# Retention and convolution mixing layer followed by a gated feed-forward layer

A Trainium2 kernel in raw Bass, and a series of changes to it. Each change is traced through the code, then its result is given.

PE, ACT, DVE, Pool and SP each run their own instruction stream, and only semaphores order one stream against another. A loop over eight 128-token tiles computes the retention output and the layer norm of the convolution, with its intermediates in fixed PSUM banks. From tile 6 on, PE interleaves `out_job`, the output projection: each job accumulates `three_pass` products of high and low parts in bank `out_bank(i)`, and `wo_evac(i)` on ACT copies the bank to `mixT`. Output weights pass through four slots: SP loads them, `w_split_hi` on ACT and `w_split_lo` on DVE split them, and `s_wlo` releases the job. `s_wojob` counts finished jobs, and `s_wo` counts evacuations above an offset of `CREDIT_AB`.

## The inputs

The reference program's inputs, by name, type and shape:

~~~text
x_prompt: float32 [1, 1024, 1024]
x_sample: float32 [8, 1, 1024]
state_ret: float32 [1, 8, 4, 128, 128]
state_conv: float32 [1, 8, 30, 512]
meta_tokens: float32 [16, 1024]
norm_mix_pre: float32 [1, 1024]
norm_mix_post: float32 [1, 1024]
norm_ffn_pre: float32 [1, 1024]
norm_ffn_post: float32 [1, 1024]
w_in: float32 [1, 1024, 3072]
conv_w: float32 [1, 31, 512]
conv_b: float32 [1, 512]
conv_ln_g: float32 [1, 512]
conv_ln_b: float32 [1, 512]
w_out: float32 [1, 1024, 1024]
w_ffn_in: float32 [1, 1024, 5632]
w_ffn_out: float32 [1, 2816, 1024]
~~~

## The kernel

This version passes the check below. Parts that the changes do not touch are left out, as marked.

~~~python
from contextlib import ExitStack
import concourse.bass as bass
from concourse import mybir
ALU = mybir.AluOpType
ACT = mybir.ActivationFunctionType
AX_X = mybir.AxisListType.X
F32 = mybir.dt.float32
F32R = mybir.dt.float32r
P = 128
D = 1024
SEQ = 1024
META = 16
NS = 8
H = 4
DH = 128
RW = H * DH
CC = D - RW
CT = CC // P
CW = 31
DFF = 2816
KT = D // P
EPS = 1e-6
PAST = 8192
ROPE_BASE = 10000.0
T_IN = META + SEQ + NS
T_OUT = SEQ + NS
TILES = SEQ // P
IN_CHUNKS = [(0, 350), (350, 350), (700, T_IN - 700)]
OC = T_OUT // 3
OUT_CHUNKS = [(i * OC, OC) for i in range(3)]
UPAD = CW - 1
UCOLS = UPAD + T_IN
NG = DFF // (2 * P)
SLOTS = 4
FRAW = 3
FSLOTS = 6
N_IN = 24
N_OUT = 8
TAPS = (CT - 1) * CW
OUT_TILES = [(i * P, P) for i in range(TILES)] + [(SEQ, NS)]
MIX_STEPS = [((12, 13, 14, 15, 16), ()), ((17,), ()), ((18, 19, 20), ()), ((21,), ()), ((22,), ()), ((23,), ()),
             ((), ((0, 0),)), ((), ((0, 1),)), ((), ((1, 0),)), ((), ((1, 1),)), ((), ((2, 0), (2, 1)))]
DVE_ADDS = (4, 6, 8)
PAIRS = [(0, 2), (2, 4), (4, 6), (6, TILES)]
LEADS = 2
C_DECEND, C_DECMETA, C_EPS = 128, 132, 136
N_TAB = 140
def gammas():
    return [1.0 - 2.0 ** (-5.0 - h) for h in range(H)]
def build(nc, x_prompt, x_sample, state_ret, state_conv, meta, n_mix_pre, n_mix_post, n_ffn_pre,
          n_ffn_post, w_in, conv_w, conv_b, ln_g, ln_b, w_out, w_ffn_in, w_ffn_out,
          tab, tab_mask, tab_rope,
          y_prompt, y_sample, ret_prompt, conv_prompt, ret_sample, conv_sample):
    ctx = ExitStack()
    with ctx:
        def at(name, shape, off, dt=F32):
            return nc.alloc_sbuf_tensor_at(name, shape, dt, offset=off)
        def sem(name):
            return ctx.enter_context(nc.semaphore(name))
        A = (nc.sbuf_base + 31) // 32 * 32
        half_in, half_out = KT * T_IN * 4, KT * T_OUT * 4
        B = A + 2 * half_in
        C = B + 2 * half_in
        CTAIL = C + SLOTS * 4096 + SLOTS * 8192
        DD = C + SLOTS * 4096 + FSLOTS * 8192
# ... lines 66 to 98 left out
        R = at("R", [P, 2, H, DH], CTAIL + 2048)
        ST = at("ST", [P, 2, H, P], CTAIL + 6144)
# ... lines 101 to 104 left out
        sconv = at("sconv", [4 * (CW - 1), 2, CC], CTAIL + 6144)
        sprod = at("sprod", [P, CT, NS, CW - 1], CTAIL + 10240)
        cwrows = at("cwrows", [CW + 3, CC], CTAIL + 14080)
        tapp = at("tapp", [P, 2, SEQ], CTAIL + 6144)
# ... lines 109 to 112 left out
        sq3 = at("sq3", [P, D], C + FRAW * 4096)
        u = at("u", [P, CT, UCOLS], DD)
        cacc = at("cacc", [P, 2, SEQ], DD + CT * UCOLS * 4)
        yn = at("yn", [P, 2, CC], DD + CT * UCOLS * 4)
        sg = at("sg", [P, 2, OC], DD + 5 * 4096)
        small = DD + CT * UCOLS * 4 + 2 * SEQ * 4
        t_sm = at("t_sm", [P, N_TAB], small)
        cw = at("cw", [P, CT, CW + 3], small + 608)
        ys = at("ys", [P, CT, NS], small + 1152)
        ysc = at("ysc", [P, CT, NS], small + 1280)
        st = at("st", [P, 160], small + 1408)
        nhalf = at("nhalf", [P, H], small + 2048)
# ... lines 125 to 130 left out
        ps = ctx.enter_context(nc.psum_tensor("ps", [P, 8, 512], F32))
# ... lines 132 to 140 left out
        s_job = sem("in_job_done")
        s_ab, s_t1, s_vg = sem("ab_evacuated"), sem("qk_times_cos"), sem("vg_evacuated")
        s_sg, s_glu, s_sw, s_rot = sem("sigmoid_done"), sem("glu_done"), sem("qk_swapped"), sem("qk_rotated")
        s_sws = sem("swapped_times_sin")
        s_tap, s_ptap, s_pprod = sem("conv_tap_done"), sem("tile0_tap_summed"), sem("tile0_tap_product")
        s_ysd = sem("sample_conv_done")
        s_smT, s_smc, s_vs, s_vm, s_km = (sem(n) for n in (
            "small_rows_transposed", "conv_rows_copied", "v_sample_done", "v_meta_done", "k_meta_done"))
        s_vTt, s_S, s_vtok, s_ktok, s_st, s_O, s_kv, s_R, s_sq, s_red, s_ovar, s_orstd, s_on, s_oT, s_ret, s_rhi, s_rlo = (
            sem(n) for n in ("v_transposed", "scores_done", "v_tok_done", "k_tok_done", "scores_masked", "o_done",
                             "kv_done", "R_done", "o_squared", "o_sumsq", "o_var", "o_rstd", "o_normed",
# ... lines 152 to 154 left out
        s_rp, s_cpout, s_csout = sem("ret_prompt_out"), sem("conv_prompt_out"), sem("conv_sample_out")
        s_yT, s_bn, s_bna, s_lvar, s_lrstd, s_nm, s_yn, s_ynT, s_cs, s_chi, s_clo = (sem(n) for n in (
            "y_transposed", "bn_stats_done", "bn_aggr_done", "ln_var", "ln_rstd", "ln_shift", "y_normed",
            "yn_transposed", "conv_out", "conv_hi", "conv_lo"))
        s_rsout = [sem(f"ret_sample_out{i}") for i in range(H)]
        s_state = [sem(f"state_in{i}") for i in range(H)]
        s_os, s_osc, s_osT, s_ossq, s_osvar, s_osr, s_osn, s_osb, s_osg, s_oshi, s_oslo = (
            sem(n) for n in ("os_done", "os_copied",
                             "os_transposed", "os_sumsq", "os_var", "os_rstd", "os_normed", "os_back", "os_gated",
                             "os_hi", "os_lo"))
        s_wojob, s_wo = sem("out_job_done"), sem("out_evacuated")
        s_gains = sem("gains_in")
        s_h_in = [sem(f"h_in{t}") for t in range(9)]
# ... lines 168 to 179 left out
        def ffn_part(j, first):
            return (j % 2, j // 2) if first else divmod(j, 3)
        CREDIT_AB = 6
        def in_bank(r, c):
            return (r % 2) * 3 + c
        def three_pass(out, hi, lo, mhi, mlo, first, last):
            nc.tensor.matmul(out, hi, mhi, start=first, stop=False)
            nc.tensor.matmul(out, lo, mhi, start=False, stop=False)
            return nc.tensor.matmul(out, hi, mlo, start=False, stop=last)
        def o_bank(n):
            return 3 + 2 * (n % 2) if n < 4 else 3
        def out_bank(i):
            return (6, 6, 0, 6)[i] if i < 4 else 2 - 2 * (i % 2) if i < 12 else i % 4
        def rows_of(t):
            return META + NS if t == 0 else P
        @block.sync
        def _(sp):
            sp.dma_start(t_sm[:, :], tab[:, :]).then_inc(s_tab, 16)
            sp.dma_start(gain_pre[:, :], n_mix_pre[0:1, :].to_broadcast([P, D])).then_inc(s_gpre, 16)
            w_in_v = w_in[0].rearrange("(k p) n -> p k n", p=P)
            w_out_v = w_out[0].rearrange("(k p) n -> p k n", p=P)
            w_gu_v = w_ffn_in[0].rearrange("(k p) n -> p k n", p=P)
            def load_unit(r, cols, done):
                sp.wait_ge(s_wlo, done)
                sp.dma_start(raw[:, r, :].rearrange("p (k n) -> p k n", k=KT), cols).then_inc(raw_in[r], 16)
            def load_ab(un):
                c0 = 4 * RW + un % 2 * CC + un // 2 * P
                load_unit(un % SLOTS, w_in_v[:, :, c0:c0 + P], un + 1)
# ... lines 208 to 233 left out
            for r in range(SLOTS):
                sp.wait_ge(s_rsout[r], 16)
                sp.wait_ge(s_os, r + 1)
                load_unit(r, w_out_v[:, :, r * P:(r + 1) * P], N_IN + r + 1)
            sp.wait_ge(s_R, TILES + 1)
            sp.dma_start(ret_prompt[0, 0].rearrange("h d e -> d h e"), R[:, TILES % 2]).then_inc(s_rp, 16)
            for r in range(SLOTS):
                load_unit(r, w_out_v[:, :, (SLOTS + r) * P:(SLOTS + r + 1) * P], N_IN + SLOTS + r + 1)
# ... lines 242 to 262 left out
            for t in range(9):
# ... lines 264 to 266 left out
                else:
                    sp.wait_ge(s_y, t + 1 - sum(d < t for d in DVE_ADDS))
                dst = y_prompt[0, c0:c0 + n, :] if t < TILES else y_sample[:, 0, :]
                sp.dma_start(dst, o_last[0:n, t, :]).then_inc(s_yout, 16)
            sp.wait_ge(s_yout, 9 * 16)
# ... lines 272 to 276 left out
        def _(pool):
            g = nc.gpsimd
            def power(dst, src, wait, count, done):
                pool.wait_ge(wait, count)
                g.tensor_tensor(dst, src, nhalf[0:src.shape[0], 0:src.shape[1]], ALU.pow).then_inc(done, 1)
# ... lines 282 to 288 left out
            def pool_tap(k):
                pool.wait_ge(s_pprod, k + 1)
                if k >= 2:
                    pool.wait_ge(s_ptap, k - 1)
                dst = u[:, 0, META:META + SEQ] if k == CW - 1 else cacc[:, 1, :]
                g.tensor_tensor(dst, cacc[:, 1, :], tapp[:, k % 2, :], ALU.add).then_inc(s_ptap, 1)
# ... lines 295 to 297 left out
            for j in range(24):
# ... lines 299 to 304 left out
                pool.wait_ge(s_sws, j + 1)
                pool.wait_ge(s_t1, CREDIT_AB + j + 1)
                g.tensor_tensor(dst, rc[:, j % 2, 0:n], sw, ALU.add).then_inc(s_rot, 1)
                if j % 2:
                    pool_tap(18 + j // 2)
            pool_tap(CW - 1)
            def ln_power(n):
                m = P if n < TILES else NS
                q = 80 + 3 * (n % 2)
                power(st[0:m, q + 1:q + 2], st[0:m, q:q + 1], s_lvar, n + 1, s_lrstd)
            def conv_lo(i):
                pool.wait_ge(s_chi, i + 1)
                c = slice(PAIRS[i][0] * P, PAIRS[i][1] * P) if i < len(PAIRS) else slice(SEQ, T_OUT)
                src = u[:, :, META + c.start:META + c.stop] if i < len(PAIRS) else ys[:, :, :]
                g.tensor_tensor(mix_lo[:, H:KT, c], src, mix_hi[:, H:KT, c].bitcast(F32),
                                ALU.subtract).then_inc(s_clo, 1)
# ... lines 321 to 333 left out
            def mix_power(t):
                n = OUT_TILES[t][1]
                power(st[0:n, 114 + t:115 + t], st[0:n, 105 + t:106 + t], s_mvar, t + 1, s_mr)
            def h_power(t):
                n = OUT_TILES[t][1]
                power(st[0:n, 141 + t:142 + t], st[0:n, 132 + t:133 + t], s_hvar, t + 1, s_hr)
            def act_lo_part(i, j, first):
                f, c = ffn_part(j, first)
                c0, n = OUT_CHUNKS[c]
                pool.wait_ge(s_ahi, 6 * i + j + 1)
                g.tensor_tensor(act_lo[:, f, c0:c0 + n], sg[:, j % 2, :],
                                act_hi[:, f, c0:c0 + n].bitcast(F32), ALU.subtract).then_inc(s_alo, 1)
# ... lines 346 to 361 left out
            def out_power(t):
                n, q = OUT_TILES[t][1], 86 + 3 * (t % 2)
                power(st[0:n, q + 2:q + 3], st[0:n, q + 1:q + 2], s_fvar, t + 1, s_fr)
# ... lines 365 to 373 left out
        def _(act):
# ... lines 375 to 383 left out
            def x_square(t):
                n = rows_of(t)
                act.wait_ge(s_x[t], 32 if t == 0 else 16)
                if t >= 1:
                    act.wait_ge(s_ss, t)
                s.activation(junk0[0:n, :], x_st[0:n, t, :], ACT.Square,
                             accum_out=st[0:n, t:t + 1]).then_inc(s_ss, 1)
            def x_hi(t):
# ... lines 392 to 396 left out
                else:
                    c0 = META + (t - 1) * P
                    s.copy(xn_hi[:, :, c0:c0 + P], src).then_inc(s_xhi, 1)
            def w_split_hi(n):
                act.wait_ge(raw_in[n % SLOTS], 16 * (n // SLOTS + 1))
                m = n - SLOTS
                if 0 <= m < N_IN - SLOTS:
                    act.wait_ge(s_job, 3 * (m + 1))
                if N_IN - SLOTS <= m < N_IN:
                    act.wait_ge(s_job, 3 * N_IN - SLOTS + m - (N_IN - SLOTS) + 1)
                elif m >= N_IN:
                    act.wait_ge(s_wojob, 2 * SLOTS + m - N_IN + 1)
                s.copy(w_hi[:, n % SLOTS, :], raw[:, n % SLOTS, :]).then_inc(s_whi, 1)
            x_square(0)
            x_square(1)
            for t in range(9):
# ... lines 413 to 415 left out
                if t in (2, 5):
                    w_split_hi(t // 3)
            act.wait_ge(s_cwT, 1)
            s.copy(cw[:, :, :], ps[:, 6, 0:CT * (CW + 3)].rearrange("p (a n) -> p a n", a=CT)).then_inc(s_cw, 1)
            def tap_product(k):
                w = CW - 1 - k
# ... lines 422 to 432 left out
            for un in range(N_IN - SLOTS):
                w_split_hi(un + LEADS)
                kind, r = divmod(un, 4)
                if un < 8:
                    kind, r = un % 2, un // 2
                for c, (c0, n) in enumerate(IN_CHUNKS):
# ... lines 439 to 442 left out
                    if kind == 0:
                        s.copy(u[:, r, UPAD + c0:UPAD + c0 + n], src).then_inc(s_ab, 1)
                    elif kind == 1:
                        if jg >= 2:
                            act.wait_ge(s_glu, jg - 1)
                        s.activation(swp[:, jg % 2, 0:n], src, ACT.Sigmoid).then_inc(s_ab, 1)
                    elif kind <= 3:
                        jj = j - 24
                        act.wait_ge(s_glu, 12)
# ... lines 452 to 455 left out
                    else:
                        s.copy(vT[:, r, c0:c0 + n], src).then_inc(s_vg, 1)
                    if 2 <= un < 8:
                        tap_product(3 * (un - 2) + c)
                    elif 24 <= j < 48 and j % 2:
                        tap_product(18 + (j - 24) // 2)
                    elif j == 48:
                        tap_product(CW - 1)
            w_split_hi(N_IN - 2)
            w_split_hi(N_IN - 1)
            def g_silu(j):
                c0, n = IN_CHUNKS[j // H]
                act.wait_ge(s_job, 3 * (N_IN - SLOTS) + j + 1)
                act.wait_ge(s_rot, 24)
                s.activation(gT[:, j % H, c0:c0 + n], ps[:, 6, 0:n], ACT.Silu).then_inc(s_vg, 1)
            g_silu(0)
            act.wait_ge(s_ptap, CW - 1)
# ... lines 473 to 477 left out
            def v_tok(n):
                c0 = META + n * P
                act.wait_ge(s_vTt, n + 1)
                s.copy(vT[:, :, c0:c0 + P], ps[:, 0, :].rearrange("p (a n) -> p a n", a=H)).then_inc(s_vtok, 1)
            def ret_hi(i):
                a, b = PAIRS[i]
                act.wait_ge(s_ret, b)
                s.copy(mix_hi[:, 0:H, a * P:b * P], gT[:, :, META + a * P:META + b * P]).then_inc(s_rhi, 1)
            def conv_hi(i):
                c = slice(PAIRS[i][0] * P, PAIRS[i][1] * P) if i < len(PAIRS) else slice(SEQ, T_OUT)
                if i == 0:
                    act.wait_ge(s_job, 3 * N_IN)
                act.wait_ge(s_cs, CT * (PAIRS[i][1] if i < len(PAIRS) else TILES + 1))
                src = u[:, :, META + c.start:META + c.stop] if i < len(PAIRS) else ys[:, :, :]
                s.copy(mix_hi[:, H:KT, c], src).then_inc(s_chi, 1)
            def wo_evac(i):
                c0, w = OUT_CHUNKS[i % 12 // SLOTS]
                act.wait_ge(s_kv, TILES - 1 if i == 0 else TILES + 1)
                act.wait_ge(s_wojob, i + 1)
                s.copy(mixT[:, i // 12 * SLOTS + i % SLOTS, c0:c0 + w], ps[:, out_bank(i), 0:w]).then_inc(s_wo, 1)
            def y_norm(n):
                m = P if n < TILES else NS
                q = 80 + 3 * (n % 2)
                act.wait_ge(s_nm, n + 1)
                if n >= 2:
                    act.wait_ge(s_ynT, n - 1)
                if n == 0:
                    act.wait_ge(s_tap, TAPS)
                    act.wait_ge(s_ptap, CW - 1)
                s.activation(yn[0:m, n % 2, :], ps[0:m, 7, :], ACT.Identity,
                             bias=st[0:m, q + 2:q + 3], scale=st[0:m, q + 1:q + 2]).then_inc(s_yn, 1)
            def y_silu(n):
                m = P if n < TILES else NS
                c0 = META + n * P
                act.wait_ge(s_ynT, n + 1)
                for ct in range(CT):
                    dst = u[:, ct, c0:c0 + P] if n < TILES else ys[:, ct, :]
                    s.activation(dst, ps[:, 7, ct * P:ct * P + m], ACT.Silu,
                                 bias=cw[:, ct, CW + 2:CW + 3], scale=cw[:, ct, CW + 1:CW + 2]).then_inc(s_cs, 1)
            g_silu(1)
            v_tok(0)
            for n in range(TILES):
                if n + 1 < TILES:
                    v_tok(n + 1)
                if n == 6:
                    w_split_hi(N_IN)
                if n == 7:
                    w_split_hi(N_IN + 3)
                if n >= 1:
                    y_silu(n - 1)
                if n == 6:
                    w_split_hi(N_IN + 1)
                if n < 5:
                    g_silu(2 * n + 2)
                act.wait_ge(s_O, n + 1)
                if n == 0:
                    act.wait_ge(s_csout, 32)
                if n >= 1:
                    act.wait_ge(s_red, n)
                s.activation(sqj[:, :, :], ps[:, o_bank(n), :].rearrange("p (a n) -> p a n", a=H),
                             ACT.Square).then_inc(s_sq, 1)
                if n == 6:
                    wo_evac(0)
                    w_split_hi(N_IN + 2)
                if n == 7:
                    wo_evac(1)
                    conv_hi(2)
                    wo_evac(2)
                y_norm(n)
                if n < 5:
                    g_silu(2 * n + 3)
                if n == 5:
                    conv_hi(0)
                    ret_hi(0)
                    conv_hi(1)
                    ret_hi(1)
                if n == 7:
                    ret_hi(2)
                    wo_evac(3)
            y_silu(7)
            y_norm(8)
            wo_evac(4)
            y_silu(8)
            act.wait_ge(s_os, H)
            s.copy(osT[:, :, :], ps[:, 5, 0:H * NS].rearrange("p (a n) -> p a n", a=H)).then_inc(s_osc, 1)
            conv_hi(3)
            conv_hi(4)
            wo_evac(5)
            act.wait_ge(s_osT, 1)
            s.activation(ost[:, :], ps[0:H * NS, 5, P:2 * P], ACT.Square,
                         accum_out=st[0:H * NS, 59:60]).then_inc(s_ossq, 1)
            ret_hi(3)
            wo_evac(6)
            act.wait_ge(s_osr, 1)
            s.activation(ost[:, :], ps[0:H * NS, 5, P:2 * P], ACT.Copy,
                         scale=st[0:H * NS, 61:62]).then_inc(s_osn, 1)
            wo_evac(7)
            act.wait_ge(s_osg, 1)
            s.copy(mix_hi[:, 0:H, SEQ:T_OUT], osT[:, :, :]).then_inc(s_oshi, 1)
            def f_split_hi_first(r):
                act.wait_ge(fraw_in[r % FRAW], 16 * (r // FRAW + 1))
                act.wait_ge(s_wojob, 5 * SLOTS + r + 1)
                s.copy(w_hi[:, r, :], f_raw[:, r % FRAW, :]).then_inc(f_whi, 1)
            for i in range(2 * SLOTS, 3 * SLOTS):
                wo_evac(i)
                if i >= 2 * SLOTS:
                    w_split_hi(N_IN + i - SLOTS)
            def mix_sum(t):
                n = OUT_TILES[t][1]
                act.wait_ge(s_mT, t + 1)
                if t == 1:
                    act.wait_ge(s_mss, 1)
                elif t >= 2:
                    act.wait_ge(s_hss, t - 1)
                s.activation(sq3[0:n, :], ps2[0:n, 2, :], ACT.Square,
                             accum_out=st[0:n, 96 + t:97 + t]).then_inc(s_mss, 1)
# ... lines 594 to 601 left out
            def xf_split_hi(t):
                c0, n = OUT_TILES[t]
                act.wait_ge(s_hT, t + 1)
                src = ps2[:, 3, :].rearrange("p (k n) -> p k n", k=KT)
                for i in range(2):
                    s.copy(xf_his[i][:, :, c0:c0 + n], src[:, 4 * i:4 * i + 4, 0:n]).then_inc(s_fhi, 1)
            def act_silu(i, j):
                act.wait_ge(s_gate, 6 * i + j + 1)
                act.wait_ge(s_alo, 6 * i + j + 1)
                s.activation(sg[:, j % 2, :], ps[:, j % 2, 0:OC], ACT.Silu).then_inc(s_silu, 1)
            def act_hi_part(i, j, first):
                f, c = ffn_part(j, first)
                c0, n = OUT_CHUNKS[c]
                act.wait_ge(s_prod, 6 * i + j + 3)
                s.copy(act_hi[:, f, c0:c0 + n], sg[:, j % 2, :]).then_inc(s_ahi, 1)
            act.wait_ge(s_wlo, SLOTS + N_IN + N_OUT)
            for t in range(11):
                for i in MIX_STEPS[t][0]:
                    wo_evac(i)
                if t in (8, 10):
                    act_hi_part(0, (t - 8) // 2, True)
                if t in (7, 9):
                    act_silu(0, (t - 7) // 2)
                if t == 5:
                    for l in range(5, 9):
                        c0, n = OUT_TILES[l]
                        src = x_prompt[0, c0:c0 + n, :] if l < TILES else x_sample[:, 0, :]
                        act.dma_start(h[l][0:n, :], src).then_inc(s_h_in[l], 16)
                if t < 9:
# ... lines 631 to 639 left out
            def ffn_hi(slot, raw_slot, count):
                act.wait_ge(fraw_in[raw_slot], count)
                dst = w_hi[:, slot, :] if slot < SLOTS else fx_hi[:, slot - SLOTS, :]
                s.copy(dst, f_raw[:, raw_slot, :]).then_inc(f_whi, 1)
# ... lines 644 to 669 left out
        def _(dve):
# ... lines 671 to 676 left out
            def x_var(t):
                n = rows_of(t)
                dve.wait_ge(s_ss, t + 1)
                v.tensor_scalar(st[0:n, 10 + t:11 + t], st[0:n, t:t + 1], 1.0 / D, EPS,
                                ALU.mult, ALU.add).then_inc(s_var, 1)
# ... lines 682 to 689 left out
            def x_lo(t):
# ... lines 691 to 697 left out
                else:
                    c0 = META + (t - 1) * P
                    v.tensor_tensor(xn_lo[:, :, c0:c0 + P], src, xn_hi[:, :, c0:c0 + P].bitcast(F32),
                                    ALU.subtract).then_inc(s_xlo, 1)
            def w_split_lo(n):
                dve.wait_ge(s_whi, n + 1)
                v.tensor_tensor(w_lo[:, n % SLOTS, :], raw[:, n % SLOTS, :],
                                w_hi[:, n % SLOTS, :].bitcast(F32), ALU.subtract).then_inc(s_wlo, 1)
# ... lines 706 to 729 left out
            def sample_taps():
# ... lines 731 to 741 left out
                v.tensor_tensor(ysc[:, :, :], ysc[:, :, :],
                                cw[:, :, CW:CW + 1].to_broadcast([P, CT, NS]), ALU.add).then_inc(s_ysc, 1)
            tap = 0
            for un in range(N_IN - SLOTS):
# ... lines 746 to 751 left out
                for c, (c0, n) in enumerate(IN_CHUNKS):
                    j = 3 * un + c
                    jg = 3 * r + c
                    if kind == 1:
                        dve.wait_ge(s_ab, CREDIT_AB + j + 1)
                        if jg == 0:
                            dve.wait_ge(s_upad, 1)
# ... lines 759 to 769 left out
                    if un == 7 and c == 2:
                        dve.wait_ge(s_glu, 12)
                        dve.wait_ge(s_ysc, 1)
                        for ct in range(CT):
                            v.scalar_tensor_tensor(out=ys[:, ct, :], in0=u[:, ct, UPAD + META + SEQ:UCOLS],
                                                   scalar=cw[:, ct, CW - 1:CW], in1=ysc[:, ct, :],
                                                   op0=ALU.mult, op1=ALU.add).then_inc(s_ysd, 1)
                    for _ in range(0 if un < 4 else 2):
                        if tap < TAPS:
                            conv_tap(tap)
                            tap += 1
            w_split_lo(N_IN - 2)
            w_split_lo(N_IN - 1)
            dve.wait_ge(s_rot, 24)
            dve.wait_ge(s_ptap, CW - 1)
# ... lines 785 to 790 left out
            def state_update(b):
                dve.wait_ge(s_vb, b + 1)
                dve.wait_ge(s_sgam, H)
                dve.wait_ge(s_kcol, 1)
                for hh in range(H):
                    sv = state_sb[:, hh, b, :]
                    ins = v.scalar_tensor_tensor(out=sv, in0=ps[:, 7, hh * DH:(hh + 1) * DH],
                                                 scalar=kcol[:, hh, b:b + 1], in1=sv, op0=ALU.mult, op1=ALU.add)
                ins.then_inc(s_vbd, 1)
            def mask_scores(n):
                dve.wait_ge(s_S, n + 1)
                if n == 0:
                    dve.wait_ge(s_kv, 1)
                if n >= 2:
                    dve.wait_ge(s_O, n - 1)
                v.tensor_tensor(ST[:, n % 2], ps[:, 2, :].rearrange("p (a n) -> p a n", a=H),
                                mask[:, :, :], ALU.mult).then_inc(s_st, 1)
            def k_tok(n):
                c0 = META + n * P
                v.tensor_tensor(kT[:, :, c0:c0 + P], ps[:, 1, :].rearrange("p (a n) -> p a n", a=H),
                                t_sm[:, C_DECEND:C_DECEND + H].unsqueeze(2).to_broadcast([P, H, DH]),
                                ALU.mult).then_inc(s_ktok, 1)
            def ret_out(n):
                c0 = META + n * P
                dve.wait_ge(s_oT, n + 1)
                dve.wait_ge(s_vg, CREDIT_AB + 12 + (4 if c0 + P <= IN_CHUNKS[1][0] else 8 if c0 + P <= IN_CHUNKS[2][0] else 12))
                gg = gT[:, :, c0:c0 + P]
                v.tensor_tensor(gg, ps[:, 1, :].rearrange("p (a n) -> p a n", a=H), gg, ALU.mult).then_inc(s_ret, 1)
            def ret_lo(i):
                a, b = PAIRS[i]
                dve.wait_ge(s_rhi, i + 1)
                v.tensor_tensor(mix_lo[:, 0:H, a * P:b * P], gT[:, :, META + a * P:META + b * P],
                                mix_hi[:, 0:H, a * P:b * P].bitcast(F32), ALU.subtract).then_inc(s_rlo, 1)
            def ln_stats(n):
                m = P if n < TILES else NS
                dve.wait_ge(s_yT, n + 1)
                v.bn_stats(st[0:m, 72:78], ps[0:m, 7, :]).then_inc(s_bn, 1)
                dve.wait_ge(s_bn, n + 1)
                v.bn_aggr(st[0:m, 78:80], st[0:m, 72:78]).then_inc(s_bna, 1)
                dve.wait_ge(s_bna, n + 1)
                q = 80 + 3 * (n % 2)
                if n >= 2:
                    dve.wait_ge(s_yn, n - 1)
                v.tensor_scalar(st[0:m, q:q + 1], st[0:m, 79:80], 1.0, EPS, ALU.mult, ALU.add).then_inc(s_lvar, 1)
            def ln_shift(n):
                m = P if n < TILES else NS
                q = 80 + 3 * (n % 2)
                dve.wait_ge(s_lrstd, n + 1)
                v.tensor_scalar(st[0:m, q + 2:q + 3], st[0:m, 78:79], st[0:m, q + 1:q + 2], -1.0,
                                ALU.mult, ALU.mult).then_inc(s_nm, 1)
            dve.wait_ge(s_kv, 1)
            v.tensor_copy(R[:, 0], ps[:, 4, :].rearrange("p (a n) -> p a n", a=H)).then_inc(s_R, 1)
            mask_scores(0)
            k_tok(0)
            gam = gammas()
            for n in range(TILES):
                if n + 1 < TILES:
                    mask_scores(n + 1)
                    k_tok(n + 1)
                if n == 6:
                    w_split_lo(N_IN)
                    w_split_lo(N_IN + 1)
                if n == 7:
                    w_split_lo(N_IN + 3)
                if 1 <= n < 5:
                    state_update(2 * n - 2)
                dve.wait_ge(s_sq, n + 1)
                v.tensor_reduce(st[:, 24:28], sqj[:, :, :], AX_X, ALU.add).then_inc(s_red, 1)
                dve.wait_ge(s_red, n + 1)
                v.scalar_tensor_tensor(out=st[:, 28:32], in0=st[:, 24:28], scalar=1.0 / DH,
                                       in1=t_sm[:, C_EPS:C_EPS + H], op0=ALU.mult, op1=ALU.add).then_inc(s_ovar, 1)
                dve.wait_ge(s_kv, n + 2)
                dve.wait_ge(s_R, n + 1)
                if n == 0:
                    dve.wait_ge(s_cpout, 16)
                for hh in range(H):
                    ins = v.scalar_tensor_tensor(out=R[:, (n + 1) % 2, hh, :], in0=R[:, n % 2, hh, :],
                                                 scalar=gam[hh] ** P, in1=ps[:, 4, hh * DH:(hh + 1) * DH],
                                                 op0=ALU.mult, op1=ALU.add)
                ins.then_inc(s_R, 1)
                dve.wait_ge(s_orstd, n + 1)
                c0 = META + n * P
                v.tensor_tensor(qT[:, :, c0:c0 + P], ps[:, o_bank(n), :].rearrange("p (a n) -> p a n", a=H),
                                st[:, 32:36].unsqueeze(2).to_broadcast([P, H, DH]), ALU.mult).then_inc(s_on, 1)
                ln_stats(n)
                ln_shift(n)
                if 1 <= n < 5:
                    state_update(2 * n - 1)
                if n >= 1:
                    ret_out(n - 1)
                if n == 5:
                    ret_lo(0)
                    ret_lo(1)
                if n == 6:
                    w_split_lo(N_IN + 2)
                if n == 7:
                    ret_lo(2)
            ln_stats(8)
            ln_shift(8)
            ret_out(TILES - 1)
            dve.wait_ge(s_ossq, 1)
            v.tensor_scalar(st[0:H * NS, 60:61], st[0:H * NS, 59:60], 1.0 / DH, EPS,
                            ALU.mult, ALU.add).then_inc(s_osvar, 1)
            ret_lo(3)
            dve.wait_ge(s_osb, 1)
            v.tensor_tensor(osT[:, :, :], ps[:, 5, 2 * P:2 * P + H * NS].rearrange("p (a n) -> p a n", a=H),
                            gT[:, :, META + SEQ:T_IN], ALU.mult).then_inc(s_osg, 1)
            dve.wait_ge(s_oshi, 1)
            v.tensor_tensor(mix_lo[:, 0:H, SEQ:T_OUT], osT[:, :, :], mix_hi[:, 0:H, SEQ:T_OUT].bitcast(F32),
                            ALU.subtract).then_inc(s_oslo, 1)
            def f_split_lo(slot, raw_slot, count):
                dve.wait_ge(f_whi, count)
                hi = w_hi[:, slot, :] if slot < SLOTS else fx_hi[:, slot - SLOTS, :]
                lo = w_lo[:, slot, :] if slot < SLOTS else fx_lo[:, slot - SLOTS, :]
                v.tensor_tensor(lo, f_raw[:, raw_slot, :], hi.bitcast(F32), ALU.subtract).then_inc(f_wlo, 1)
            for n in range(N_IN + SLOTS, N_IN + N_OUT):
                w_split_lo(n)
            dve.wait_ge(s_gains, 32)
            def mix_var(t):
                n = OUT_TILES[t][1]
                dve.wait_ge(s_mss, t + 1)
                v.tensor_scalar(st[0:n, 105 + t:106 + t], st[0:n, 96 + t:97 + t], 1.0 / D, EPS,
                                ALU.mult, ALU.add).then_inc(s_mvar, 1)
# ... lines 914 to 921 left out
            def h_var(t):
                n = OUT_TILES[t][1]
                dve.wait_ge(s_hss, t + 1)
                v.tensor_scalar(st[0:n, 132 + t:133 + t], st[0:n, 123 + t:124 + t], 1.0 / D, EPS,
                                ALU.mult, ALU.add).then_inc(s_hvar, 1)
# ... lines 927 to 941 left out
            def product(i, j):
                dve.wait_ge(s_up, 6 * i + j + 1)
                dve.wait_ge(s_silu, 6 * i + j + 1)
                v.tensor_tensor(sg[:, j % 2, :], ps[:, 2 + j % 2, 0:OC], sg[:, j % 2, :], ALU.mult).then_inc(s_prod, 1)
# ... lines 946 to 961 left out
            def out_var(t):
                n, q = OUT_TILES[t][1], 86 + 3 * (t % 2)
                dve.wait_ge(s_fss, t + 1)
                v.tensor_scalar(st[0:n, q + 1:q + 2], st[0:n, q:q + 1], 1.0 / D, EPS,
                                ALU.mult, ALU.add).then_inc(s_fvar, 1)
            def out_scale(t):
                n, q = OUT_TILES[t][1], 86 + 3 * (t % 2)
                dve.wait_ge(s_glast, 16)
                dve.wait_ge(s_fr, t + 1)
                v.scalar_tensor_tensor(out=o_last[0:n, t, :], in0=ps2[0:n, t % 2, :], scalar=st[0:n, q + 2:q + 3],
                                       in1=g_last[0:n, :], op0=ALU.mult, op1=ALU.mult).then_inc(s_fsc, 1)
            def out_add(t):
                n = OUT_TILES[t][1]
                dve.wait_ge(s_fsc, t + 1)
                v.tensor_tensor(o_last[0:n, t, :], o_last[0:n, t, :], h[t][0:n, :], ALU.add).then_inc(s_yd, 1)
# ... lines 977 to 1015 left out
        def _(pe):
# ... lines 1017 to 1028 left out
            def unit(r, c, c0, n, mhi, mlo):
                out = ps[:, in_bank(r, c), 0:n]
                for k in range(KT):
                    ins = three_pass(out, w_hi[:, r, k * P:(k + 1) * P], w_lo[:, r, k * P:(k + 1) * P],
                                     mhi[:, k, c0:c0 + n], mlo[:, k, c0:c0 + n], k == 0, k == KT - 1)
                return ins
# ... lines 1035 to 1073 left out
            project(2, 4, (s_ab, 24), s_t1, IN_CHUNKS, xn_hi, xn_lo, s_job)
            project(4, 5, (s_t1, 24), s_vg, IN_CHUNKS, xn_hi, xn_lo, s_job)
            def g_job(j):
                r, (c0, n) = j % H, IN_CHUNKS[j // H]
                if j < H:
                    pe.wait_ge(s_wlo, SLOTS + N_IN - SLOTS + r + 1)
                if j >= 1:
                    pe.wait_ge(s_vg, CREDIT_AB + 12 + j)
                for k in range(KT):
                    ins = three_pass(ps[:, 6, 0:n], w_hi[:, r, k * P:(k + 1) * P], w_lo[:, r, k * P:(k + 1) * P],
                                     xn_hi[:, k, c0:c0 + n], xn_lo[:, k, c0:c0 + n], k == 0, k == KT - 1)
                ins.then_inc(s_job, 1)
            g_job(0)
            pe.wait_ge(s_vg, CREDIT_AB + 12)
            pe.wait_ge(s_rot, 24)
            for hh in range(H):
# ... lines 1090 to 1096 left out
            def kv(ins_k, ins_v, rows):
                for hh in range(H):
                    ins = mm(ps[:, 4, hh * DH:(hh + 1) * DH], ins_k[0:rows, hh, :], ins_v[0:rows, hh, :],
                             start=True, stop=True)
                ins.then_inc(s_kv, 1)
            def load_chunk(n):
                c = slice(META + n * P, META + (n + 1) * P)
                if n == 0:
                    pe.wait_ge(s_vm, 1)
                else:
                    pe.wait_ge(s_vtok, n)
                for hh in range(H):
                    ins = tr(ps[:, 0, hh * DH:(hh + 1) * DH], vT[:, hh, c], ident)
                ins.then_inc(s_vTt, 1)
                if n == 0:
                    pe.wait_ge(s_km, 1)
                    pe.wait_ge(s_vs, 1)
                elif n < 3:
                    pe.wait_ge(s_ktok, n)
                else:
# ... lines 1117 to 1125 left out
            def o_back(n):
                c = slice(META + n * P, META + (n + 1) * P)
                pe.wait_ge(s_on, n + 1)
                pe.wait_ge(s_ktok, min(n + 3, TILES))
                if n >= 1:
                    pe.wait_ge(s_ret, n)
# ... lines 1132 to 1134 left out
            def v_spread(b):
                if b % 2 == 0:
                    pe.wait_ge(s_vs, 1)
                    pe.wait_ge(s_cs, CT * (b // 2 + 1))
                else:
                    pe.wait_ge(s_yn, (b + 1) // 2 + 1)
                mm(ps[:, 7, :], ident[0:NS, b:b + 1].to_broadcast([NS, P]), v_s[:, :, :],
                   start=True, stop=True).then_inc(s_vb, 1)
            def y_tok(n):
                m = P if n < TILES else NS
                if n == 0:
                    pe.wait_ge(s_tap, TAPS)
                    pe.wait_ge(s_ptap, CW - 1)
                    pe.wait_ge(s_ysd, CT)
                elif n < 5:
                    pe.wait_ge(s_vbd, 2 * n - 1)
                else:
                    pe.wait_ge(s_cs, CT * n)
                for ct in range(CT):
                    src = u[:, ct, META + n * P:META + (n + 1) * P] if n < TILES else ys[:, ct, :]
                    ins = tr(ps[0:m, 7, ct * P:(ct + 1) * P], src, ident)
                ins.then_inc(s_yT, 1)
            def y_back(n):
                m = P if n < TILES else NS
                pe.wait_ge(s_yn, n + 1)
                if 1 <= n < 5:
                    pe.wait_ge(s_vbd, 2 * n)
                for ct in range(CT):
                    ins = tr(ps[:, 7, ct * P:ct * P + m], yn[0:m, n % 2, ct * P:(ct + 1) * P], ident[0:m, 0:m])
                ins.then_inc(s_ynT, 1)
            def sample_o(hh):
                if hh == 0:
                    pe.wait_ge(s_vbd, NS)
                    pe.wait_ge(s_on, 4)
                for b in range(NS):
                    ins = mm(ps[:, 5, hh * NS + b:hh * NS + b + 1], state_sb[:, hh, b, :],
                             qT[:, hh, META + SEQ + b:META + SEQ + b + 1], start=True, stop=True)
                ins.then_inc(s_os, 1)
            def out_job(i):
                turn, (c, r) = i // 12, divmod(i % 12, SLOTS)
                c0, n = OUT_CHUNKS[c]
                if c == 0:
                    pe.wait_ge(s_wlo, SLOTS + N_IN + SLOTS * turn + r + 1)
                if i >= 16:
                    pe.wait_ge(s_wo, CREDIT_AB + i - 3)
                elif i >= 12:
                    pe.wait_ge(s_wo, CREDIT_AB + 12)
                elif i == 0:
                    pe.wait_ge(s_vg, CREDIT_AB + 24)
                elif i == 1:
                    pe.wait_ge(s_wo, CREDIT_AB + 1)
                elif i == 2:
                    pe.wait_ge(s_vtok, TILES)
                elif i == 4:
                    pe.wait_ge(s_st, TILES)
                else:
                    pe.wait_ge(s_wo, CREDIT_AB + i - 1)
                if i < 12 and r == 0:
                    last = (2, 3, 4)[c]
                    pe.wait_ge(s_clo, last + (c == 2))
                    pe.wait_ge(s_rlo, last)
                    if c == 2:
                        pe.wait_ge(s_oslo, 1)
                for k in range(KT):
                    ins = three_pass(ps[:, out_bank(i), 0:n], w_hi[:, r, k * P:(k + 1) * P],
                                     w_lo[:, r, k * P:(k + 1) * P], mix_hi[:, k, c0:c0 + n],
                                     mix_lo[:, k, c0:c0 + n], k == 0, k == KT - 1)
                ins.then_inc(s_wojob, 1)
# ... lines 1203 to 1207 left out
            for n in range(TILES):
                c = slice(META + n * P, META + (n + 1) * P)
                if n + 1 < TILES:
                    load_chunk(n + 1)
                if n >= 1:
# ... lines 1213 to 1217 left out
                pe.wait_ge(s_st, n + 1)
                pe.wait_ge(s_vtok, n + 1)
                pe.wait_ge(s_R, n + 1)
                if n == 0:
                    pe.wait_ge(s_smc, 2)
                if n >= 2:
                    pe.wait_ge(s_on, n - 1 if n < 5 else n)
                for hh in range(H):
                    out = ps[:, o_bank(n), hh * DH:(hh + 1) * DH]
                    mm(out, ST[:, n % 2, hh, :], vT[:, hh, c], start=True, stop=False)
                    ins = mm(out, qT[:, hh, c], R[:, n % 2, hh, :], start=False, stop=True)
                ins.then_inc(s_O, 1)
                pe.wait_ge(s_ktok, n + 1)
                kv(kT[:, :, c], vT[:, :, c], P)
                if n == 5:
                    sample_o(0)
                    sample_o(1)
                if n >= 6:
                    out_job(2 * n - 12)
                y_tok(n)
                if n == 5:
                    sample_o(2)
                    sample_o(3)
                if n < 5:
                    g_job(2 * n + 3)
                if 1 <= n < 5:
                    v_spread(2 * n - 1)
                if n >= 1:
                    o_back(n - 1)
                if n >= 6:
                    out_job(2 * n - 11)
            y_back(7)
            y_tok(8)
            out_job(4)
            y_back(8)
            o_back(TILES - 1)
            out_job(5)
            pe.wait_ge(s_osc, 1)
# ... lines 1256 to 1262 left out
            def mix_back(t):
                c0, n = OUT_TILES[t]
                pe.wait_ge(s_wo, CREDIT_AB + 12 + 4 * (1 if t < 2 else 2 if t < 5 else 3))
                if t >= 1:
                    pe.wait_ge(s_mg, t)
# ... lines 1268 to 1278 left out
            def gate_up_job(i, j, first, parts=(0, 1)):
# ... lines 1280 to 1282 left out
                if first:
                    pe.wait_ge(s_flo, (6, 12, 18)[c])
                    if j < 2:
                        pe.wait_ge(s_wo, CREDIT_AB + 24)
                pe.wait_ge(s_prod, 6 * i + j + 1)
                for part in parts:
# ... lines 1289 to 1357 left out
_INS = ["x_prompt", "x_sample", "state_ret", "state_conv", "meta_tokens", "norm_mix_pre", "norm_mix_post",
        "norm_ffn_pre", "norm_ffn_post", "w_in", "conv_w", "conv_b", "conv_ln_g", "conv_ln_b", "w_out",
        "w_ffn_in", "w_ffn_out"]
_OUTS = [(1, SEQ, D), (NS, 1, D), (1, 1, H, DH, DH), (1, 1, CW - 1, CC), (1, NS, H, DH, DH), (1, NS, CW - 1, CC)]
def kernel(**inputs):
# ... lines 1363 to 1371 left out
    for name, a in arrays.items():
        args.append(nc.dram_tensor(name, a.shape, F32, kind="ExternalInput").ap())
    for i, shape in enumerate(_OUTS):
        args.append(nc.dram_tensor(f"out_{i}", shape, F32, kind="ExternalOutput").ap())
# ... lines 1376 to 1379 left out
~~~

## The check

Each version is built for the chip and then run in the instruction-level simulator with its race detector on. The run must end, and the outputs must be finite and agree with the reference within bounds. A version can fail by a data race (a PSUM bank conflict among them), a semaphore race, a deadlock, NaN or inf, wrong values, a read of memory that it has not written, or a refusal by the build. The simulator fills memory that was never written with NaN and refuses most reads of bytes that still belong to an earlier tile.

## Change 1, to the kernel above

~~~diff
--- before.py
+++ after.py
@@ -189,7 +189,7 @@
         def o_bank(n):
             return 3 + 2 * (n % 2) if n < 4 else 3
         def out_bank(i):
-            return (6, 6, 0, 6)[i] if i < 4 else 2 - 2 * (i % 2) if i < 12 else i % 4
+            return 6 if i < 4 else 2 * (i % 2) if i < 12 else i % 4
         def rows_of(t):
             return META + NS if t == 0 else P
         @block.sync
@@ -522,11 +522,9 @@
                 if n == 6:
                     w_split_hi(N_IN)
                 if n == 7:
-                    w_split_hi(N_IN + 3)
+                    wo_evac(1)
                 if n >= 1:
                     y_silu(n - 1)
-                if n == 6:
-                    w_split_hi(N_IN + 1)
                 if n < 5:
                     g_silu(2 * n + 2)
                 act.wait_ge(s_O, n + 1)
@@ -538,9 +536,9 @@
                              ACT.Square).then_inc(s_sq, 1)
                 if n == 6:
                     wo_evac(0)
+                    w_split_hi(N_IN + 1)
+                if n == 7:
                     w_split_hi(N_IN + 2)
-                if n == 7:
-                    wo_evac(1)
                     conv_hi(2)
                     wo_evac(2)
                 y_norm(n)
@@ -552,6 +550,7 @@
                     conv_hi(1)
                     ret_hi(1)
                 if n == 7:
+                    w_split_hi(N_IN + 3)
                     ret_hi(2)
                     wo_evac(3)
             y_silu(7)
@@ -849,9 +848,6 @@
                     k_tok(n + 1)
                 if n == 6:
                     w_split_lo(N_IN)
-                    w_split_lo(N_IN + 1)
-                if n == 7:
-                    w_split_lo(N_IN + 3)
                 if 1 <= n < 5:
                     state_update(2 * n - 2)
                 dve.wait_ge(s_sq, n + 1)
@@ -872,6 +868,8 @@
                 c0 = META + n * P
                 v.tensor_tensor(qT[:, :, c0:c0 + P], ps[:, o_bank(n), :].rearrange("p (a n) -> p a n", a=H),
                                 st[:, 32:36].unsqueeze(2).to_broadcast([P, H, DH]), ALU.mult).then_inc(s_on, 1)
+                if n == 7:
+                    w_split_lo(N_IN + 2)
                 ln_stats(n)
                 ln_shift(n)
                 if 1 <= n < 5:
@@ -882,8 +880,9 @@
                     ret_lo(0)
                     ret_lo(1)
                 if n == 6:
-                    w_split_lo(N_IN + 2)
+                    w_split_lo(N_IN + 1)
                 if n == 7:
+                    w_split_lo(N_IN + 3)
                     ret_lo(2)
             ln_stats(8)
             ln_shift(8)
@@ -1178,14 +1177,14 @@
                 if i >= 16:
                     pe.wait_ge(s_wo, CREDIT_AB + i - 3)
                 elif i >= 12:
-                    pe.wait_ge(s_wo, CREDIT_AB + 12)
+                    pe.wait_ge(s_wo, CREDIT_AB + (11 if i < 14 else 12))
                 elif i == 0:
                     pe.wait_ge(s_vg, CREDIT_AB + 24)
-                elif i == 1:
-                    pe.wait_ge(s_wo, CREDIT_AB + 1)
-                elif i == 2:
+                elif i < 4:
+                    pe.wait_ge(s_wo, CREDIT_AB + i)
+                elif i == 4:
                     pe.wait_ge(s_vtok, TILES)
-                elif i == 4:
+                elif i == 5:
                     pe.wait_ge(s_st, TILES)
                 else:
                     pe.wait_ge(s_wo, CREDIT_AB + i - 1)
@@ -1230,14 +1229,11 @@
                 pe.wait_ge(s_ktok, n + 1)
                 kv(kT[:, :, c], vT[:, :, c], P)
                 if n == 5:
-                    sample_o(0)
-                    sample_o(1)
+                    for hh in range(H):
+                        sample_o(hh)
                 if n >= 6:
                     out_job(2 * n - 12)
                 y_tok(n)
-                if n == 5:
-                    sample_o(2)
-                    sample_o(3)
                 if n < 5:
                     g_job(2 * n + 3)
                 if 1 <= n < 5:
~~~

The change puts `out_job(0)` to `out_job(3)` in bank 6 and the next eight in banks 0 and 2, revises the PE waits to match, and reorders `wo_evac(1)`, the weight splits and `sample_o`. Two things are to be checked: whether every bank's last reader has finished when `out_job` overwrites it, and whether the reordered ACT, DVE and PE streams contain no circular wait.

`out_job(0)` waits for `s_vg` at `CREDIT_AB + 24`, supplied by the twelfth `g_silu`, bank 6's reader before it. `wo_evac` calls stay in ascending order, so jobs 1 to 3, waiting for `CREDIT_AB + i` on `s_wo`, follow the read of job i - 1. Job 4 takes bank 0 after `s_vtok` 8, from `v_tok(7)`; job 5 takes bank 2 after `s_st` 8, from `mask_scores(7)`. Jobs 6 to 11 wait for i - 1 reads, including job i - 2 of the same bank. Job 12 needs job 10's read, count 11; job 14 needs job 11's, count 12. Job 13's bank 1 was read by `ret_out(7)`, ahead of the `s_rlo` 4 that job 8 awaits. Jobs 15 and later keep their banks and waits. Each bank is free.

In iteration 7, `wo_evac(1)` needs job 1 and `s_kv` 9, both ahead of `out_job(2)` on PE. Job 2's low split needs the Square and precedes `ln_stats(7)`. Job 3's split follows `y_norm(7)`, fed by `y_tok(7)` ahead of job 3. `sample_o(0)` waits for `s_vbd` 8 and `s_on` 4, supplied by iterations 4 and 3. No chain closes.

Verdict: it passes the check.

Result: the version passed the check.

## Change 2, to the kernel above

~~~diff
--- before.py
+++ after.py
@@ -38,6 +38,7 @@
 N_OUT = 8
 TAPS = (CT - 1) * CW
 OUT_TILES = [(i * P, P) for i in range(TILES)] + [(SEQ, NS)]
+LN_STEPS = [(0,), (1,), (2,), (3,), (4,), (5,), (6, 7), (8,)]
 MIX_STEPS = [((12, 13, 14, 15, 16), ()), ((17,), ()), ((18, 19, 20), ()), ((21,), ()), ((22,), ()), ((23,), ()),
              ((), ((0, 0),)), ((), ((0, 1),)), ((), ((1, 0),)), ((), ((1, 1),)), ((), ((2, 0), (2, 1)))]
 DVE_ADDS = (4, 6, 8)
@@ -189,7 +190,9 @@
         def o_bank(n):
             return 3 + 2 * (n % 2) if n < 4 else 3
         def out_bank(i):
-            return (6, 6, 0, 6)[i] if i < 4 else 2 - 2 * (i % 2) if i < 12 else i % 4
+            return 2 * (i % 2) if i < 12 else i % 4
+        def y_bank(t):
+            return 7 if t < 5 else 6
         def rows_of(t):
             return META + NS if t == 0 else P
         @block.sync
~~~

The change alternates `out_bank` between banks 0 and 2 for the first twelve jobs, and adds `LN_STEPS` and `y_bank`, leaving every wait as it was. Two things are to be checked: whether `v_tok(7)` and `mask_scores(7)` have read banks 0 and 2 before `out_job(0)` and `out_job(1)` write them, and whether `wo_evac(2)` has read bank 0 before `out_job(4)` writes it.

ACT issues `v_tok(7)` at `n == 6`, ahead of `w_split_hi(N_IN)`. `w_split_lo(N_IN)` waits for that split, and `out_job(0)` waits for the resulting `s_wlo` count. The Trainium skill's PSUM page gives ScalarE and VectorE strict FIFO queues, so bank 0 has been read. DVE issues `mask_scores(7)` ahead of `w_split_lo(N_IN + 1)`, for which `out_job(1)` waits, so bank 2 has been read too.

`out_job(1)` waits for one read on `s_wo`, so job 2, behind it on PE, finds job 0 taken out of bank 0. Job 3 waits for two reads, which frees bank 2. Job 4's wait for `s_st` 8 does not cover `wo_evac(2)`. PE issues `y_back(7)` ahead of job 4, and that call waits for `s_yn` 8 from `y_norm(7)`, which ACT issues behind `wo_evac(2)`. Bank 0 is free for job 4. From job 5 to job 11, i - 1 reads cover job i - 2, the bank's previous job, and jobs 12 to 15 wait for all twelve. The waits and their order are unchanged, so no circle arises.

Verdict: it passes the check.

Result: the version passed the check.

## Change 3, on top of change 1

~~~diff
--- before.py
+++ after.py
@@ -521,8 +521,6 @@
                     v_tok(n + 1)
                 if n == 6:
                     w_split_hi(N_IN)
-                if n == 7:
-                    wo_evac(1)
                 if n >= 1:
                     y_silu(n - 1)
                 if n < 5:
@@ -538,6 +536,7 @@
                     wo_evac(0)
                     w_split_hi(N_IN + 1)
                 if n == 7:
+                    wo_evac(1)
                     w_split_hi(N_IN + 2)
                     conv_hi(2)
                     wo_evac(2)
@@ -570,14 +569,15 @@
             act.wait_ge(s_osr, 1)
             s.activation(ost[:, :], ps[0:H * NS, 5, P:2 * P], ACT.Copy,
                          scale=st[0:H * NS, 61:62]).then_inc(s_osn, 1)
-            wo_evac(7)
+            wo_evac(4)
+            wo_evac(5)
             act.wait_ge(s_osg, 1)
             s.copy(mix_hi[:, 0:H, SEQ:T_OUT], osT[:, :, :]).then_inc(s_oshi, 1)
             def f_split_hi_first(r):
                 act.wait_ge(fraw_in[r % FRAW], 16 * (r // FRAW + 1))
                 act.wait_ge(s_wojob, 5 * SLOTS + r + 1)
                 s.copy(w_hi[:, r, :], f_raw[:, r % FRAW, :]).then_inc(f_whi, 1)
-            for i in range(2 * SLOTS, 3 * SLOTS):
+            for i in range(6, 3 * SLOTS):
                 wo_evac(i)
                 if i >= 2 * SLOTS:
                     w_split_hi(N_IN + i - SLOTS)
~~~

The change moves `wo_evac(1)` behind the `n == 7` Square, replaces `wo_evac(7)` with `wo_evac(4)` and `wo_evac(5)`, and starts the closing loop at 6. Two things are to be checked: whether ACT reaches `wo_evac(1)` without needing PE work behind `out_job(2)`, and whether each `wo_evac(i)` call finds job `i`'s result in its bank and each `s_wo` count stands for a distinct job.

At `n == 7` the Square waits for `s_O` 8 and `s_red` 7, and `wo_evac(1)` for `s_kv` 9 and `s_wojob` 2. PE issues the `s_O` matmuls, tile 7's `kv` and job 1 ahead of `out_job(2)`; `s_red` 7 is DVE's iteration 6. The `y_silu(6)` now ahead of them needs `y_back(6)`, which lies before tile 7's `s_st` wait, since `y_tok(7)` awaits `s_cs` 28 and no `y_back` stands between. ACT reaches `wo_evac(1)` with nothing owed by later PE work.

ACT's calls now run 0 to 6, then 4, 5, 6, 7 and on. `wo_evac(6)` waited for `s_wojob` 7, so the repeated `wo_evac(4)` finds job 6's sum in bank 0. The repeated `wo_evac(5)` needs only `s_wojob` 6, already met, and reads bank 2. `out_job(7)` writes bank 2 once `s_wo` shows six reads, the sixth being the first `wo_evac(5)`. In the version it starts from, `wo_evac(7)` stood here awaiting job 7, so job 7 needs nothing ACT issues afterwards.

PE's write and ACT's read of bank 2 are therefore unordered, a collision on the chip by the Trainium skill's PSUM page. Job 6's sum in job 4's `mixT` place and the three surplus `s_wo` counts come to light only later.

Verdict: it fails with a data race.

Result: the version failed with a data race.

~~~text
PsumBankConflict: PSUM bank conflict (core 0): Activation READ(ps) and the earlier PE WRITE(ps) both use PSUM bank 2, partitions 0-31, and nothing orders them: the earlier instruction is PE instruction #2350 and engine Activation is only synchronized with PE instructions through #2341. Two engines may not access one 2048-byte PSUM bank within the same 32-partition quadrant at the same time, reads included and whether or not their bytes overlap (here partitions 0-127 on PE and 0-127 on Activation): the bank is one single-ported RAM per partition and the hardware does not arbitrate. On trn2 the NEFF runs to completion and NRT reports TRAINIUM_NC_ERROR_TYPE_PSUM_COLLISION (NRT_EXEC_COMPLETED_WITH_ERR, code 1004), a colliding read can return corrupted data and a colliding Activation or DVE write is mostly dropped; measured for every pairing of a PE write, an Activation read or write and a DVE read or write in one block, clean across quadrants and across banks. Order the two with a semaphore wait, or put them on different banks. (neuron-cc's scheduler fences such pairs, in a pass concourse does not run; Tile serializes the accesses to each PSUM bank.)
[cut]
~~~

## Change 4, to the kernel above

~~~diff
--- before.py
+++ after.py
@@ -571,14 +571,15 @@
             act.wait_ge(s_osr, 1)
             s.activation(ost[:, :], ps[0:H * NS, 5, P:2 * P], ACT.Copy,
                          scale=st[0:H * NS, 61:62]).then_inc(s_osn, 1)
-            wo_evac(7)
+            wo_evac(4)
+            wo_evac(5)
             act.wait_ge(s_osg, 1)
             s.copy(mix_hi[:, 0:H, SEQ:T_OUT], osT[:, :, :]).then_inc(s_oshi, 1)
             def f_split_hi_first(r):
                 act.wait_ge(fraw_in[r % FRAW], 16 * (r // FRAW + 1))
                 act.wait_ge(s_wojob, 5 * SLOTS + r + 1)
                 s.copy(w_hi[:, r, :], f_raw[:, r % FRAW, :]).then_inc(f_whi, 1)
-            for i in range(2 * SLOTS, 3 * SLOTS):
+            for i in range(6, 3 * SLOTS):
                 wo_evac(i)
                 if i >= 2 * SLOTS:
                     w_split_hi(N_IN + i - SLOTS)
~~~

The change replaces `wo_evac(7)` after the `s_osn` activation with `wo_evac(4)` and `wo_evac(5)`, and starts the closing `wo_evac` loop at 6 instead of 8. Two things are to be checked: whether each `wo_evac(i)` call reads its bank while the bank holds job `i`'s result, and whether the `s_wo` counts awaited by `out_job` and `mix_back` still imply the evacuations they stand for.

ACT's `wo_evac` calls now run 0 to 6, then 4, 5, 6, 7 and on to 11. Jobs 4 and 6 use bank 2, jobs 5 and 7 bank 0. The first `wo_evac(6)` waited for `s_wojob` 7, so the repeated `wo_evac(4)` finds job 6's sum in bank 2 and copies it into job 4's place in `mixT`. The repeated `wo_evac(5)` waits for `s_wojob` 6, already met, and reads bank 0.

`out_job(7)` writes bank 0 after `s_wo` reaches `CREDIT_AB + 6`, which the first `wo_evac(5)` supplied. Before the change `wo_evac(7)` stood at this spot awaiting job 7, so job 7 needs nothing ACT issues after it. No wait orders PE's matmuls against ACT's second read of bank 0. The Trainium skill's PSUM page makes such an overlap a hardware collision.

The counts are wrong as well: the repeats add three, so `s_wo` 8, which job 9 takes for job 7's read, comes from `wo_evac(4)`. Job 9 is two jobs behind job 7, so bank 0 is contested first.

Verdict: it fails with a data race.

Result: the version failed with a data race.

~~~text
PsumBankConflict: PSUM bank conflict (core 0): Activation READ(ps) and the earlier PE WRITE(ps) both use PSUM bank 0, partitions 0-31, and nothing orders them: the earlier instruction is PE instruction #2350 and engine Activation is only synchronized with PE instructions through #2341. Two engines may not access one 2048-byte PSUM bank within the same 32-partition quadrant at the same time, reads included and whether or not their bytes overlap (here partitions 0-127 on PE and 0-127 on Activation): the bank is one single-ported RAM per partition and the hardware does not arbitrate. On trn2 the NEFF runs to completion and NRT reports TRAINIUM_NC_ERROR_TYPE_PSUM_COLLISION (NRT_EXEC_COMPLETED_WITH_ERR, code 1004), a colliding read can return corrupted data and a colliding Activation or DVE write is mostly dropped; measured for every pairing of a PE write, an Activation read or write and a DVE read or write in one block, clean across quadrants and across banks. Order the two with a semaphore wait, or put them on different banks. (neuron-cc's scheduler fences such pairs, in a pass concourse does not run; Tile serializes the accesses to each PSUM bank.)
[cut]
~~~

## Change 5, on top of change 1

~~~diff
--- before.py
+++ after.py
@@ -492,7 +492,7 @@
                 s.copy(mix_hi[:, H:KT, c], src).then_inc(s_chi, 1)
             def wo_evac(i):
                 c0, w = OUT_CHUNKS[i % 12 // SLOTS]
-                act.wait_ge(s_kv, TILES - 1 if i == 0 else TILES + 1)
+                act.wait_ge(s_kv, TILES - 1 if i < 2 else TILES + 1)
                 act.wait_ge(s_wojob, i + 1)
                 s.copy(mixT[:, i // 12 * SLOTS + i % SLOTS, c0:c0 + w], ps[:, out_bank(i), 0:w]).then_inc(s_wo, 1)
             def y_norm(n):
@@ -538,6 +538,7 @@
                     wo_evac(0)
                     w_split_hi(N_IN + 1)
                 if n == 7:
+                    wo_evac(1)
                     w_split_hi(N_IN + 2)
                     conv_hi(2)
                     wo_evac(2)
~~~

The change lowers the `s_kv` count for `wo_evac(1)` to `TILES - 1` and adds a `wo_evac(1)` call behind the `n == 7` Square. Two things are to be checked: whether the `mixT` bytes that `wo_evac(1)` writes have no pending reader at that `s_kv` count, and whether `out_job(2)` writes bank 6 only after every `wo_evac(1)` read, with each `s_wo` count matching its job.

`wo_evac` reads bank `out_bank(i)` and writes `mixT`; `kv` writes bank 4 and reads `kT` and `vT`. Its `s_kv` wait therefore guards storage that `mixT` shares with those operands. The meta `kv` counts 1 and tile n's counts n + 2, so the old 9 meant tile 7's `kv` and the new 7 means tile 5's. `s_wojob` 2 adds tile 6, whose `kv` precedes job 1 on PE. Tile 7's `kv` comes after job 1 and waits for `s_ktok`, `s_st`, `s_vtok` and `s_R`, none of which ACT's `wo_evac(1)` signals. ACT can overwrite `kT` or `vT` columns that tile 7's `kv` has still to read, and nothing orders the two.

`wo_evac(1)` is now called twice, ahead of `y_silu(6)` and behind the Square. The first call brings `s_wo` to `CREDIT_AB + 2`, but `out_job(2)` also needs `w_split_hi(N_IN + 2)`, which ACT issues behind the second call, so that read of bank 6 is safe. Every later `s_wo` count is one too high. PE issues tile 7's `kv` ahead of `out_job(2)`, so the unordered operand read is met first.

Verdict: it fails with a data race.

Result: the version failed with a data race.

~~~text
RaceCondition: Single-core race (core 0)
READ(kT_59) without proper synchronization with prior op WRITE(mixT_66) which is Activation instruction #239, but this READ is only synchronized with Activation instructions through #238.
Prior Instruction I-1291 : ACT TensorCopy wait:S[out_job_done]>=2 out=[dt.float32@mixT_66_set+1032:[[8256, 128], [1, 344]]] in=[dt.float32@ps_set+3072:[[4096, 128], [1, 344]]]  update:S[out_evacuated]++1
Current Instruction I-5176 :  PE Matmult wait:S[k_tok_done]>=8 out=[dt.float32@ps_set+2048:[[4096, 128], [1, 128]]] in=[dt.float32@vT_60_set+912:[[4192, 128], [1, 128]], dt.float32@kT_59_set+912:[[4192, 128], [1, 128]]] start_tensor_calc=True stop_tensor_calc=True tile_size=(128, 128) tile_position=(0, 0) 
~~~
